# A change to a kernel

A Trainium2 kernel in raw Bass. Each change is traced through the code before it is run; then its result is given, and at the end why.

## The inputs

From the reference program:

~~~python
D_MODEL = 1024
BATCH = 1
SEQ = 256
DEPTH = 2
CHUNK = 64
Q_BLOCK = 128
PLE_DIM = 256
D_FF = 2816
CONV_DIM = 512
CONV_GROUPS = 8
CONV_K = 3
N_HEADS = 8
NOPE_DIM = 128
ROPE_DIM = 64
V_DIM = 128
Q_LORA = 384
KV_LORA = 256
ROPE_THETA = 10000.0
EPS = 1e-6
QK_DIM = NOPE_DIM + ROPE_DIM
ATTN_SCALE = QK_DIM ** -0.5
IN_SPLITS = (CONV_DIM, CONV_DIM, CONV_DIM, Q_LORA, KV_LORA, ROPE_DIM, D_MODEL, D_MODEL)
IN_COLS = sum(IN_SPLITS)
GLA_HEADS = 4
GLA_DK = D_MODEL // 2 // GLA_HEADS
GLA_DV = D_MODEL // GLA_HEADS
GLA_GATE_RANK = 16
GLA_TAU = 16.0
GLA_CHUNK = 64
NSA_HEADS = 16
NSA_GROUPS = 4
NSA_HPG = NSA_HEADS // NSA_GROUPS
NSA_HEAD_DIM = D_MODEL // NSA_HEADS
CMP_BLOCK = 32
CMP_STRIDE = 16
CMP_HIDDEN = 256
SLC_BLOCK = 64
SLC_TOP_N = 16
WINDOW = 512
ROPE_THETA_2 = 500000.0
ROT_DIM = NSA_HEAD_DIM // 4
N_EXPERTS = 16
N_EXPERT_GROUPS = 4
EXPERTS_PER_GROUP = N_EXPERTS // N_EXPERT_GROUPS
TOP_K = 2
D_FF_EXPERT = D_MODEL // 4
DN_ALPHA = (2 * DEPTH) ** 0.25
def setup_inputs(seed=0):
    out = dict(first_inputs(seed))
    for name, value in second_inputs(seed + 1).items():
        if name != "x":
            out[name + "_2"] = value
    return out
def setup_inputs(seed=0):
    import zlib
    import numpy as np
    out = dict(_drawn_inputs(seed))
    spreads = {}
    factors = {'nsa_cmp_pe_2': 2.721}
    for name, (base, spread) in spreads.items():
        noise = np.random.default_rng([zlib.crc32(name.encode()), seed]).standard_normal(out[name].shape)
        drawn = base * np.exp(spread * noise) if base else spread * noise
        out[name] = __import__('jax').numpy.asarray(drawn.astype(out[name].dtype))
    for name, factor in factors.items():
        out[name] = (out[name] * factor).astype(out[name].dtype)
    return out
~~~

## The kernel

This version passes the check below. Parts that the changes do not touch are left out, as marked.

~~~python
import math
from contextlib import ExitStack, contextmanager
import numpy as np
import concourse.bass as bass
from concourse import mybir
F32 = mybir.dt.float32
F32R = mybir.dt.float32r
BF16 = mybir.dt.bfloat16
I32 = mybir.dt.int32
ALU = mybir.AluOpType
ACT = mybir.ActivationFunctionType
AX = mybir.AxisListType
P = 128
T = 256
TT = T // P
D = 1024
KD = D // P
# ... lines 18 to 32 left out
NE, EG = 16, 4
# ... lines 34 to 37 left out
ARENA = 16 * 1024
LINE = 128
SIDE = 256
FF_TRIPS = DFF // SIDE
HB = DFF // P
# ... lines 43 to 46 left out
QUADS = 3
ROWS_OF_QUADS = QUADS * P
# ... lines 49 to 69 left out
def offsets(widths):
    at, out = 0, {}
# ... lines 72 to 115 left out
    seen = end[None, None, :] <= pos[:, :, None]
# ... lines 117 to 124 left out
    more = np.where(g[None, :, None] < g[:, None, None], SLOT * np.arange(1, SPARE + 1)[None, None], 4.0 * T)
# ... lines 126 to 154 left out
        half = ROPE // 2
# ... lines 156 to 182 left out
        for half in range(2):
# ... lines 184 to 205 left out
def small_operands(a):
# ... lines 207 to 232 left out
    put("b_router", np.broadcast_to(a["moe_b_router_2"][None], (P, NE)))
# ... lines 234 to 241 left out
class Seen:
    def __init__(self, who, per_trip):
        self.who, self.per_trip, self.count, self.loops = who, per_trip, {}, []
    def more(self, sem, n=1, tag=""):
        key = sem.name + tag
        self.count[key] = self.count.get(key, 0) + n
        return self.at(sem, tag)
    def at(self, sem, tag=""):
        key = sem.name + tag
        value = self.count.get(key, 0)
        for label, trip in self.loops:
            step = self.per_trip.get((self.who, label, key), 0)
            if step:
                value = trip * step + value
        return value
    @contextmanager
    def loop(self, engine, label, trips):
        before = dict(self.count)
# ... lines 260 to 267 left out
def two_blocks(nc, per_trip, stream, consts, masks, smalls, x_in, p_in, pos_in, out):
    n_units = stream.shape[0]
    with ExitStack() as ctx:
# ... lines 271 to 294 left out
        arena_at = (nc.sbuf_usable_end - 4 * ARENA - LINE) // 512 * 512 + LINE
        arena = nc.alloc_sbuf_tensor_at("arena", [P, ARENA], F32, offset=arena_at)
        y_at = arena_at - 2 * 4 * KD * T
        y_both = nc.alloc_sbuf_tensor_at("y_both", [P, 2, KD, T], F32R, offset=y_at)
# ... lines 299 to 304 stand in the diff
        psa = ctx.enter_context(nc.psum_tensor("psa", [P, 4, 512], F32))
        psd = ctx.enter_context(nc.psum_tensor("psd", [P, 4, 512], F32))
        def psa_of(bank):
            return psa[:, bank, :]
        def psd_of(bank):
            return psd[:, bank, :]
        def view(at, *shape):
            n = math.prod(shape)
            v = arena[:, at:at + n]
            if len(shape) == 1:
                return v
            names = "abcd"[:len(shape)]
            return v.rearrange(f"p ({' '.join(names)}) -> p {' '.join(names)}",
                               **{c: s for c, s in zip(names, shape)})
# ... lines 319 to 375 left out
        r_s, r_b, r_sel, r_tmp = (view(11264 + 32 * i, TT * NE) for i in range(4))
        r_gt, r_ge = view(11392, 128), view(11520, 128)
        r_rank, r_grp, r_win, r_den = view(11648, 32), view(11680, 8), view(11688, 8), view(11696, 2)
        r_slot, r_at = view(11712, 8), view(11720, TT)
        r_group_rank = view(11776, 8)
# ... lines 381 to 386 stand in the diff
        x_flat = [t[:].rearrange("p k t -> p (k t)") for t in (x_hi, x_lo)]
        one_hot = x_flat[0][:, 0:TT * ROWS_OF_QUADS].rearrange("p (a s) -> p a s", a=TT)
        one_hot_f = one_hot.bitcast(F32)
        one_hot_t = x_flat[1][:, 0:QUADS * T].rearrange("p (q t) -> p q t", q=QUADS)
        slots_x = view(0, KD, ROWS_OF_QUADS)
        hid = view(3072, EG, QUADS, 2 * P)
        moe_gate, moe_side = (x32[:].rearrange("p k t -> p (k t)")[:, c:c + QUADS * SIDE].rearrange(
            "p (q c) -> p q c", q=QUADS) for c in (0, QUADS * SIDE))
        token_h, token_l = (t[:].rearrange("p k t -> p (k t)").rearrange("p (a d) -> p a d", a=TT)
# ... lines 396 to 412 stand in the diff
        nsa_rows = view(4096, TT, NHEADS, 32)
        nsa_v = view(6144, 2, TT, NG, DH)
        nsa_k32 = view(9216, 2, 2, T)
# ... lines 416 to 477 left out
        dve_step = sem("dve_step")
# ... lines 479 to 492 left out
        token_out, token_hi = sem("token_out"), sem("token_hi")
        logits_out, tokens_known = sem("logits_out"), sem("tokens_known")
        scores_ready = sem("scores_ready")
        group_won, ranked, slots_known = sem("group_won"), sem("ranked"), sem("slots_known")
        gates_ready, gates_out = sem("gates_ready"), sem("gates_out")
        mix_known = sem("mix_known")
        runs_known = sem("runs_known")
# ... lines 500 to 503 left out
        gathered, slots_act, slots_dve = sem("gathered"), sem("slots_act"), sem("slots_dve")
        one_hot_turned, one_hot_copied = sem("one_hot_turned"), sem("one_hot_copied")
# ... lines 506 to 514 left out
        def scattered(tt, half):
            return scatter_banks[2 * half + tt].rearrange("p (a t) -> p a t", a=2)
# ... lines 517 to 522 left out
        def four(half, acc=psa):
            return acc[:, 2 * half:2 * half + 2, :].rearrange("p a (b t) -> p (a b) t", b=2)
        @block.sync
        def _(sp):
# ... lines 527 to 531 left out
            def fetch(at):
                s = ring[0] % SLOTS
                ring[0] += 1
                for c, landed in zip(UNIT_HALVES, (raw_full[s], raw_rest[s])):
                    sp.wait_ge(lo_done, seen.more(lo_done))
                    sp.dma_start(raw[:, s, c], stream[at, :, c]).then_inc(landed, 16)
            def experts(at, layer):
                units_before = at - MOE_UNITS * layer
                for n in range(SETS):
# ... lines 541 to 547 left out
                    for i in range(2):
                        sp.dma_start(moe_w[:, EG * place + 2 * i:EG * place + 2 * i + 2, :].rearrange("p g c -> p (g c)"),
                                     stream[at + 2 * n + i]).then_inc(set_in[place], 16)
# ... lines 551 to 613 left out
        def _(act):
# ... lines 615 to 617 left out
            def step(ins):
                ins.then_inc(act_step, 1)
                act.wait_ge(act_step, seen.more(act_step))
            def split_hi():
# ... lines 622 to 625 left out
                act.activation(w_hi[:, s, UNIT_HALVES[0]], raw[:, s, UNIT_HALVES[0]], ACT.Copy).then_inc(hi_done, 1)
                act.wait_ge(raw_rest[s], seen.more(raw_rest[s], 16))
                act.activation(w_hi[:, s, UNIT_HALVES[1]], raw[:, s, UNIT_HALVES[1]], ACT.Copy).then_inc(hi_done, 1)
            def split_x(pieces, src, hi, to=0):
                for a, b in pieces:
                    act.wait_ge(x32_ready, seen.more(x32_ready))
                    act.activation(hi[:, to + a:to + b, :], src[:, a:b, :], ACT.Copy).then_inc(xh_ready, 1)
            def operand_piece(j, gains, hi):
                act.wait_ge(norm_in, seen.more(norm_in))
                for k in (2 * j, 2 * j + 1):
                    ins = act.activation(hi[:, k, :], h[:, k, :], ACT.Copy, scale=gains[:, k:k + 1])
# ... lines 637 to 659 left out
            def token_norm(i, z, banks, split=False):
# ... lines 661 to 680 left out
                def high(j):
                    lo, hi = PIECES[j]
                    act.activation(x_hi[:, lo:hi, :], h[:, lo:hi, :], ACT.Copy).then_inc(xh_ready, 1)
# ... lines 684 to 699 left out
            def feed_forward(gains, to):
# ... lines 701 to 703 left out
                for i in range(FF_TRIPS):
                    acc = hidden_banks(i)
                    act.wait_ge(unit_done, seen.more(unit_done, tag="result"))
                    act.activation(act_gate[:], acc[:, 0:2, T:2 * T], ACT.Copy).then_inc(low_copied, 1)
# ... lines 708 to 711 left out
                    act.activation(side[:, 0, :], acc[:, 2, T:2 * T], ACT.Copy).then_inc(low_copied, 1)
                    act.wait_ge(unit_done, seen.more(unit_done, tag="result"))
                    act.activation(side[:, 1, :], acc[:, 3, T:2 * T], ACT.Copy).then_inc(low_copied, 1)
                    split_hi()
                    act.wait_ge(side_ready, seen.more(side_ready))
                    act.activation(hid_both[:, 2 * i:2 * i + 2, 0, :], side[:], ACT.Copy).then_inc(hid_hi, 1)
# ... lines 718 to 726 left out
            def moe(last):
                def tokens_hi(half):
                    for tt in range(TT):
                        act.wait_ge(token_out, seen.more(token_out))
                        act.activation(token_h[:, tt, 512 * half:512 * half + 512], token_banks[2 * half + tt],
                                       ACT.Copy).then_inc(token_hi, 1)
                def silu(i):
# ... lines 734 to 740 left out
                    act.activation(moe_gate[:, q, :], run_banks[e % 2][q][:, 0:SIDE], ACT.Silu).then_inc(moe_silu, 1)
                def hidden_copied(i):
                    act.wait_ge(moe_turned, seen.more(moe_turned))
                    act.activation(hid[:, i // QUADS, i % QUADS, :], turn_banks[i % 4], ACT.Copy).then_inc(moe_hid_copied, 1)
                def out_hi(half):
                    for q in range(QUADS):
# ... lines 747 to 750 left out
                        act.activation(y_h[:, q, 512 * half:512 * half + 512], run_banks[half][q],
                                       ACT.Copy).then_inc(moe_out_hi, 1)
                def copied(n):
                    act.wait_ge(set_in[n % PLACES], seen.more(set_in[n % PLACES], 2 * 16))
                    if n >= 2:
                        act.wait_ge(set_done, before + n - 1)
                    for i in range(2):
                        act.activation(copies[n % 2][:, 2 * i, :],
                                       moe_w[:, bass.ds(groups[i] + EG * (n % PLACES), 1), :].rearrange("p a c -> p (a c)"),
                                       ACT.Copy).then_inc(act_copied, 1)
                before = SETS if last else 0
                act.wait_ge(logits_out, seen.more(logits_out))
                act.activation(r_s, psd[:, 0, 0:TT * NE], ACT.Sigmoid).then_inc(scores_ready, 1)
                tokens_hi(0)
                tokens_hi(1)
                act.preload_act_table(ACT.Silu)
# ... lines 767 to 779 stand in the diff
                    if e < EG and behind == K_SETS - 1:
                        for i in range(QUADS * e, QUADS * e + QUADS):
                            silu(i)
                    if 0 < e <= EG and behind == 0:
# ... lines 784 to 794 left out
            def attention(items, scale, probs, probs_t):
                act.preload_act_table(ACT.Exp)
                for t in range(items + 4):
                    if 0 <= t - 2 < items:
                        act.wait_ge(t_done, seen.more(t_done))
                        act.activation(probs_t[t % 2], psd[:, t % 2, 0:384], ACT.Copy).then_inc(pt_ready, 1)
# ... lines 801 to 808 left out
                    if 0 <= t - 4:
                        i = t - 4
                        act.wait_ge(pv_done, seen.more(pv_done))
                        act.activation(y_hi[:, i, :], psd[:, 2 + i % 2, 0:T], ACT.Copy).then_inc(xh_ready, 1)
# ... lines 813 to 816 left out
            for l in range(DEPTH):
# ... lines 818 to 844 left out
                units(2, lambda j: act.activation(q_n[:, 4 * j:4 * j + 4, :], four(j), ACT.Copy).then_inc(act_evac, 1))
                units(1, lambda j: act.activation(keys_n, psd[:].rearrange("p a (b t) -> p (a b) t", b=2),
                                                  ACT.Copy).then_inc(act_evac, 1))
# ... lines 848 to 853 left out
                act.activation(x_hi[:, 6:8, :], p_all[:, bass.ds(l * 2, 2), :], ACT.Copy).then_inc(act_out, 1)
                feed_forward(gain("ple"), y_hi)
                units(2, lambda j: act.activation(g_mla[:, 4 * j:4 * j + 4, :], four(j), ACT.Copy).then_inc(gate_out, 1))
# ... lines 857 to 913 left out
            for a in range(2):
# ... lines 915 to 919 left out
                act.activation(by_block(y_hi, a)[:, :, 60:62], pe_both, ACT.Copy).then_inc(xh_ready, 1)
# ... lines 921 to 939 left out
            act.activation(nsa_pt, four(1, psd), ACT.Copy).then_inc(pt_copied, 1)
# ... lines 941 to 947 left out
            for t in range(0, items + 6, 2):
# ... lines 949 to 954 left out
                if t >= 8 and t % 4 == 0:
                    i = (t - 8) // 4
                    act.wait_ge(o_summed, seen.more(o_summed))
                    act.activation(y_hi[:, i, :], psd[:, 2 + i % 2, 0:T], ACT.Copy).then_inc(xh_ready, 1)
                if 0 <= t - 2 < items:
                    act.wait_ge(t_done, seen.more(t_done))
                    act.activation(nsa_probs_t[:, (t - 2) % 4], psd[:, 0, 0:384], ACT.Copy).then_inc(pt_ready, 1)
# ... lines 962 to 967 left out
        def _(dve):
# ... lines 969 to 971 left out
            def step(ins):
                ins.then_inc(dve_step, 1)
                dve.wait_ge(dve_step, seen.more(dve_step))
            def mark(signal):
                dve.drain().then_inc(signal, 1)
            def settle():
                dve.drain()
            def split_lo():
                s = ring[0] % SLOTS
                ring[0] += 1
                for c in UNIT_HALVES:
                    dve.wait_ge(hi_done, seen.more(hi_done))
                    dve.tensor_tensor(w_lo[:, s, c], raw[:, s, c], w_hi[:, s, c], ALU.subtract).then_inc(lo_done, 1)
            def split_lo_half(half):
                s, c = ring[0] % SLOTS, UNIT_HALVES[half]
                dve.wait_ge(hi_done, seen.more(hi_done))
                dve.tensor_tensor(w_lo[:, s, c], raw[:, s, c], w_hi[:, s, c], ALU.subtract).then_inc(lo_done, 1)
                ring[0] += half
            def split_x(pieces, src, hi, lo, to=0):
                for a, b in pieces:
                    dve.wait_ge(xh_ready, seen.more(xh_ready))
                    dve.tensor_tensor(lo[:, to + a:to + b, :], src[:, a:b, :], hi[:, to + a:to + b, :],
                                      ALU.subtract).then_inc(x_ready, 1)
# ... lines 995 to 1012 left out
            def token_norm(i, z, banks, chunks, split=False):
# ... lines 1014 to 1020 left out
                for tt in range(TT):
                    dve.tensor_scalar(normal(tt, 0), z(tt, 0), tok_mv[:, tt, 0:1], tok_rstd[:, tt:tt + 1],
                                      ALU.subtract, ALU.mult).then_inc(first_normal, 1)
# ... lines 1024 to 1055 left out
            def feed_forward(gains, to):
# ... lines 1057 to 1059 left out
                for i in range(FF_TRIPS):
# ... lines 1061 to 1076 left out
                    dve.tensor_tensor(hid_both[:, k, 1, :], side[:], hid_both[:, k, 0, :], ALU.subtract).then_inc(hid_ready, 1)
                def output(b):
                    if b < KD - 1:
                        dve.wait_ge(bank_done, seen.more(bank_done))
                    else:
                        dve.wait_ge(unit_done, seen.at(unit_done, "result"))
# ... lines 1083 to 1107 left out
            def attention(items, scale, probs):
                for t in range(items + 5):
                    if 0 <= t - 5:
                        i = t - 5
                        dve.wait_ge(xh_ready, seen.more(xh_ready))
                        dve.tensor_tensor(y_lo[:, i, :], psd[:, 2 + i % 2, 0:T], y_hi[:, i, :],
                                          ALU.subtract).then_inc(o_done, 1)
# ... lines 1115 to 1141 left out
            for l in range(DEPTH):
# ... lines 1143 to 1258 left out
                dve.tensor_tensor(x_lo[:, 6:8, :], p_all[:, bass.ds(l * 2, 2), :], x_hi[:, 6:8, :],
                                  ALU.subtract).then_inc(x_ready, 1)
# ... lines 1261 to 1322 left out
            dve.tensor_tensor(gla_t.rearrange(by_chunk, c=CHUNK),
                              b_c[:, :, CHUNK - 1:CHUNK].broadcast_to([P, n_c, CHUNK]), b_c,
                              ALU.subtract).then_inc(for_act, 1)
# ... lines 1326 to 1343 left out
            settle()
# ... lines 1345 to 1376 left out
            def two_heads_normed(half):
                settle()
# ... lines 1379 to 1398 left out
            def beats(score, n_x, rank):
                def at(t, mine):
                    v = t[:, 0:n_x * EG].rearrange("p (x e) -> p x e", e=EG)
                    v = v.unsqueeze(3) if mine else v.unsqueeze(2)
                    return v.broadcast_to([P, n_x, EG, EG])
                full = slice(0, n_x * EG * EG)
                gt, ge = (t[:, full].rearrange("p (x j i) -> p x j i", j=EG, i=EG) for t in (r_gt, r_ge))
                dve.tensor_tensor(ge, at(score, False), at(score, True), ALU.is_ge)
                step(dve.tensor_tensor(gt, at(score, False), at(score, True), ALU.is_gt))
# ... lines 1408 to 1410 left out
                step(dve.tensor_reduce(rank, r_gt[:, full].rearrange("p (x i) -> p x i", i=EG), AX.X, ALU.add))
            def moe(last):
                by_token = "p (a e) -> p a e"
                x_e = "p (x e) -> p x e"
                def tokens_lo(half):
                    c = slice(512 * half, 512 * half + 512)
                    for tt in range(TT):
                        dve.wait_ge(token_hi, seen.more(token_hi))
                        ins = dve.tensor_tensor(token_l[:, tt, c], token_banks[2 * half + tt],
                                                token_h[:, tt, c].bitcast(F32), ALU.subtract)
                    return ins
                def hidden(i):
# ... lines 1423 to 1426 left out
                    dve.scalar_tensor_tensor(moe_side[:, q, :], moe_gate[:, q, :], slot_gates[:, q, e:e + 1],
                                             run_banks[e % 2][q][:, SIDE:2 * SIDE], ALU.mult, ALU.mult).then_inc(moe_hid, 1)
                def copied(n):
                    dve.wait_ge(set_in[n % PLACES], seen.more(set_in[n % PLACES], 2 * 16))
                    if n >= 2:
                        dve.wait_ge(set_done, (SETS if last else 0) + n - 1)
                    for i in range(2):
                        dve.tensor_copy(copies[n % 2][:, 2 * i + 1, :],
                                        moe_w[:, bass.ds(groups[i] + EG * (n % PLACES), 1), :].rearrange(
                                            "p a c -> p (a c)")).then_inc(dve_copied, 1)
                def out_lo(half):
                    c = slice(512 * half, 512 * half + 512)
                    for q in range(QUADS):
                        dve.wait_ge(moe_out_hi, seen.more(moe_out_hi))
                        dve.tensor_tensor(y_l[:, q, c], run_banks[half][q], y_h[:, q, c].bitcast(F32),
                                          ALU.subtract).then_inc(moe_out_lo, 1)
                def moments(half):
                    for tt in range(TT):
                        dve.wait_ge(z_done, seen.more(z_done))
                        moments_of([(tt, scatter_banks[2 * half + tt])], half)
                dve.wait_ge(scores_ready, seen.more(scores_ready))
                bias = small("b_router").unsqueeze(1).broadcast_to([P, TT, NE])
                step(dve.tensor_tensor(r_b.rearrange(by_token, a=TT), r_s.rearrange(by_token, a=TT), bias, ALU.add))
                beats(r_b, TT * NE // EG, r_rank)
                step(dve.scalar_tensor_tensor(r_tmp, r_rank, 2.0, r_b, ALU.is_lt, ALU.mult))
                step(dve.tensor_reduce(r_grp, r_tmp.rearrange(x_e, e=EG), AX.X, ALU.add))
                beats(r_grp, TT, r_group_rank)
                step(dve.tensor_scalar(r_win, r_group_rank, 1.0, None, ALU.is_lt))
                dve.sem_inc(group_won, 1)
                win = r_win.rearrange(by_token, a=TT)
                step(dve.tensor_tensor(r_place, const("places").rearrange("p (n g) -> p n g", n=2).unsqueeze(2).broadcast_to(
# ... lines 1458 to 1464 stand in the diff
                                  in_group.unsqueeze(1).unsqueeze(3).broadcast_to([P, EG, EG, SPARE]),
                                  const("more").rearrange("p (g f m) -> p g f m", g=EG, f=EG), ALU.is_gt)
                step(dve.tensor_tensor(r_slot, rank, r_win, ALU.mult))
                dve.tensor_reduce(r_spare, r_more, AX.X, ALU.add)
                step(dve.tensor_reduce(r_at, r_slot.rearrange(by_token, a=TT), AX.X, ALU.add))
# ... lines 1470 to 1472 left out
                step(dve.tensor_reduce(r_offset, r_far, AX.X, ALU.add))
                step(dve.scalar_tensor_tensor(r_offset, r_at, float(SLOT), r_offset, ALU.is_ge, ALU.mult))
                step(dve.tensor_tensor(r_at, r_near, r_offset, ALU.add))
                dve.wait_ge(ids_ready, seen.more(ids_ready))
# ... lines 1477 to 1482 stand in the diff
                dve.tensor_copy(run_group, r_group).then_inc(runs_known, 1)
                tokens_lo(1).then_inc(tokens_known, 1)
# ... lines 1485 to 1490 stand in the diff
                step(dve.tensor_tensor(r_sel, r_sel, r_s, ALU.mult))
                step(dve.tensor_reduce(r_den, r_sel.rearrange(by_token, a=TT), AX.X, ALU.add))
# ... lines 1493 to 1503 stand in the diff
                    e, behind = divmod(n - 1, K_SETS)
                    if e < EG and behind == K_SETS - 1:
                        for i in range(QUADS * e, QUADS * e + QUADS):
# ... lines 1507 to 1517 left out
            token_norm(1, scattered, turn_rest, 2, split=True)
# ... lines 1519 to 1531 left out
            def block_low(a):
                dve.wait_ge(xh_ready, seen.more(xh_ready))
                for i0 in (0, 8):
                    lo, hi = (by_block(part, a)[:, i0:i0 + 8, 0:60].rearrange("p i (c g) -> p i c g", g=NG)
                              for part in (y_lo, y_hi))
                    dve.tensor_tensor(lo, block_tokens(a, i0), hi, ALU.subtract)
                dve.tensor_tensor(by_block(y_lo, a)[:, :, 60:62], pe_both, by_block(y_hi, a)[:, :, 60:62],
                                  ALU.subtract).then_inc(x_ready, 1)
# ... lines 1540 to 1615 left out
            step(dve.tensor_reduce(top, rows_s, AX.X, ALU.max))
            dve.tensor_tensor(rows_s, rows_s, top.unsqueeze(2).broadcast_to([P, nrow, 16]),
                              ALU.subtract).then_inc(for_act, 1)
            rope_keys(0, nsa_ks, pair(3))
            dve.wait_ge(act_out, seen.more(act_out))
            step(dve.tensor_reduce(total, rows_p, AX.X, ALU.add))
# ... lines 1622 to 1632 left out
            def nsa_maximum(t):
                dve.wait_ge(s_done, seen.more(s_done))
                dve.tensor_reduce(nsa_top[:, t % 4, 0:1], psa[:, t % 4, 0:P], AX.X, ALU.max, negate=True)
# ... lines 1636 to 1644 left out
            for t in range(0, items + 6, 2):
# ... lines 1646 to 1657 left out
                if t >= 8 and t % 4 == 0:
                    i = (t - 8) // 4
                    dve.wait_ge(xh_ready, seen.more(xh_ready))
                    dve.tensor_tensor(y_lo[:, i, :], psd[:, 2 + i % 2, 0:T], y_hi[:, i, :],
                                      ALU.subtract).then_inc(o_done, 1)
# ... lines 1663 to 1668 left out
        def _(pe):
# ... lines 1670 to 1678 left out
            def settle(leave=0):
                while len(pending) > leave:
                    signal = pending.pop(0)
                    pe.wait_ge(signal, seen.more(signal))
            def product(out, w, x, first, last, weights_move=False):
                (wh, wl), (xh, xl) = w, x
                for n, (a, b) in enumerate(((wh, xh), (wh, xl), (wl, xh))):
                    lhs, rhs = (b, a) if weights_move else (a, b)
                    ins = pe.matmul(out, lhs, rhs, start=first and n == 0, stop=last and n == 2,
                                    skip_group_check=True)
# ... lines 1689 to 1734 left out
            def keep_warm(n, bank):
                for _ in range(n):
                    pe.matmul(bank, zero[:, 0:P], zero[:], start=True, stop=True, skip_group_check=True)
            def residual(out, tt, ks, first=False):
                for n, k in enumerate(ks):
                    pe.matmul(out[:, n * P:n * P + P], h[:, k, tt * P:tt * P + P], ident,
                              start=first and n == 0, stop=False, is_transpose=True, skip_group_check=True)
# ... lines 1742 to 1767 left out
            def feed_forward(operand=x):
                def gate_up(acc, part, waits=()):
                    def high(j, ks):
                        for k in ks:
                            pe.matmul(acc[:, 2 * part + j, :], parts(s, (2 * k + j) * P, (2 * k + j + 1) * P)[0],
                                      operand[2][:, :, k, :], start=k == 0, stop=False, skip_group_check=True)
                    def low(j, ks):
                        for k in ks:
                            ins = pe.matmul(acc[:, 2 * part + j, 0:T], parts(s, (2 * k + j) * P, (2 * k + j + 1) * P)[1],
                                            operand[0][:, k, :], start=False, stop=k == KD - 1, skip_group_check=True)
# ... lines 1778 to 1789 left out
                scaled, made = seen.at(gate_scaled), seen.at(side_ready)
# ... lines 1791 to 1801 left out
                hid_before = seen.at(hid_ready)
                for u in range(FF_TRIPS):
                    s = take()
                    first, after = PER_UNIT * u, PER_UNIT * u + PER_UNIT
                    for b in range(first // HB, (after - 1) // HB + 1):
                        out = output_bank(b)
                        here = range(max(first, b * HB), min(after, b * HB + HB))
                        for place in here:
                            k, at = place - b * HB, place - first
# ... lines 1811 to 1815 left out
                            pe.matmul(out, parts(s, at * P, at * P + P)[0], hid_both[:, k], start=k == 0, stop=False,
                                      skip_group_check=True)
                        for place in here:
                            k, at = place - b * HB, place - first
                            ins = pe.matmul(out[:, 0:T], parts(s, at * P, at * P + P)[1], hid_both[:, k, 0, :],
                                            start=False, stop=k == HB - 1, skip_group_check=True)
# ... lines 1822 to 1828 left out
            def moe():
                tri, w = const("earlier"), small("w_router").rearrange("p (k e) -> p k e", k=KD)
                for j, piece in enumerate(PIECES):
                    ready = (even_normed, odd_normed)[j % 2]
                    pe.wait_ge(ready, seen.more(ready))
                    for k in range(*piece):
                        for tt in range(TT):
                            ins = pe.matmul(psd[:, 0, tt * NE:tt * NE + NE], h[:, k, tt * P:tt * P + P], w[:, k, :],
                                            start=k == 0 and tt == 0, stop=k == KD - 1, skip_group_check=True)
# ... lines 1838 to 1844 left out
                keep_warm(4, psa_of(2))
                pe.wait_ge(group_won, seen.more(group_won))
                n = TT * EG
                pe.matmul(psa[:, 1, 0:n], tri, r_win, start=True, stop=False, skip_group_check=True)
                pe.matmul(psa[:, 1, EG:n], ones, r_win[:, 0:EG], start=False, stop=False, skip_group_check=True)
                for tt in range(TT):
                    ins = pe.matmul(psa[:, 1, n:n + EG], ones, r_win[:, tt * EG:tt * EG + EG], start=False, stop=tt == 1,
                                    skip_group_check=True)
                ins.then_inc(ranked, 1)
# ... lines 1854 to 1871 stand in the diff
                    sets[0] += 1
                    pe.wait_ge(set_in[n % PLACES], seen.more(set_in[n % PLACES], 2 * 16))
                    return n
# ... lines 1875 to 1884 left out
                def by_runs(n, q, out, x_of, first, last):
# ... lines 1886 to 1888 left out
                    for k in range(2):
                        for j in range(4):
                            ins = pe.matmul(out[SLOT * j:SLOT * j + SLOT, :], x_of(k, j), weights_of(n, q, j, k),
                                            start=first and k == 0, stop=last and k == 1, skip_group_check=True)
                    return ins
                def gate_up(e, m, behind=None):
                    n = take_set()
                    if e == 0:
# ... lines 1897 to 1902 stand in the diff
                        if q == QUADS - 1:
                            ins.then_inc(set_done, 1)
                        elif m == K_SETS - 1:
# ... lines 1906 to 1908 left out
                def turn(i):
                    pe.wait_ge(moe_hid, seen.more(moe_hid))
                    if i == 0:
                        pe.wait_ge(one_hot_copied, seen.more(one_hot_copied))
                    if i >= 2:
                        pe.wait_ge(moe_hid_copied, copied + i - 1)
# ... lines 1915 to 1917 left out
                def down(half, e, behind=None):
                    n = take_set()
                    for q in range(QUADS):
                        if half == 0:
                            pe.wait_ge(moe_hid_copied, copied + QUADS * e + q + 1)
                        ins = by_runs(n, q, run_banks[half][q],
# ... lines 1924 to 1931 left out
                def scatter(piece, q):
                    half, tt = piece // 2, piece % 2
                    for y_part in (y_h, y_l):
                        ins = pe.matmul(scatter_banks[piece], one_hot_t[:, q, tt * P:tt * P + P],
                                        y_part[:, q, 512 * half:512 * half + 512],
                                        start=False, stop=q == QUADS - 1 and y_part is y_l, skip_group_check=True)
                    return ins
                copied = seen.at(moe_hid_copied)
                gate_up(0, 0)
                pe.wait_ge(slots_act, seen.at(slots_act) + K_SETS - 1)
                pe.wait_ge(slots_dve, seen.at(slots_dve) + K_SETS - 1)
# ... lines 1943 to 1953 stand in the diff
                ins.then_inc(one_hot_turned, 1)
                for e in range(EG):
                    for m in range(K_SETS):
# ... lines 1957 to 1962 left out
                for e in range(EG):
                    down(1, e)
                    if e == 0:
                        pe.wait_ge(moe_out_lo, seen.more(moe_out_lo, QUADS))
                        for piece in range(4):
                            residual(scatter_banks[piece], piece % 2, range(4 * (piece // 2), 4 * (piece // 2) + 4),
# ... lines 1969 to 1980 left out
            def diagonal(out, mask):
                by_tile = "p (x c) -> p x c"
                pe.matmul(out.rearrange(by_tile, c=P)[:, 0:3:2, :], ident_bf[:],
                          mask_bf[:, mask * 384:mask * 384 + 384].rearrange(by_tile, c=P)[:, 0:3:2, :], start=True,
                          stop=False, skip_group_check=True)
            def attention(items, mask, scores, lhs_v, probs, probs_t, meanwhile):
                def score(t):
                    out = psa[:, (t + 2) % 4, 0:384]
                    diagonal(out, mask)
                    for tt in range(TT):
                        keys = P * (tt + 1)
                        terms = scores(t, tt, keys)
                        for n, (a, b) in enumerate(terms):
                            ins = pe.matmul(out[:, P * tt:P * tt + keys], a, b, start=False,
                                            stop=tt == 1 and n == len(terms) - 1, skip_group_check=True)
# ... lines 1996 to 2001 left out
                def weigh(t):
# ... lines 2003 to 2007 left out
                    pe.matmul(out, v0, probs_t[t % 2][:, 0:T], start=True, stop=False, skip_group_check=True)
                    pe.matmul(out[:, P:T], v1, probs_t[t % 2][:, T:384], start=False, stop=True,
                              skip_group_check=True).then_inc(pv_done, 1)
                for t in range(items + 3):
                    if t < items:
                        score(t)
                    if t == 2:
                        settle()
# ... lines 2016 to 2022 left out
            keep_warm(44, psa_of(2))
            seen.more(norm_in, 4)
            seen.more(sq_ready)
            for l in range(DEPTH):
# ... lines 2027 to 2038 left out
                settle(1)
# ... lines 2040 to 2042 left out
                settle(2)
                columns([block_of(b, psd) for b in range(KD)], 2, y)
                pending.append(act_evac)
                settle(1)
# ... lines 2047 to 2058 left out
                settle(1)
# ... lines 2060 to 2078 left out
                settle()
# ... lines 2080 to 2084 left out
                pe.wait_ge(norm_in, seen.at(norm_in) - 2)
# ... lines 2086 to 2101 left out
            for k in range(KD):
                part = slice(LOW * (k % 4), LOW * (k % 4) + LOW)
                ins = pe.matmul(psd[part, 0, 0:T], w_low[:, k, :], h[:, k, :], start=k < 4, stop=k >= 4,
                                skip_group_check=True)
# ... lines 2106 to 2168 left out
            for i in range(GH):
                for dv in range(2):
                    v0 = i * GDV + dv * P
                    for tt in range(TT):
                        pe.matmul(psa[:, i, dv * T + tt * P:dv * T + tt * P + P], gla_v[:, tt, v0:v0 + P],
                                  gla_scores[:, 2 * i + tt, :], start=dv == 0 and tt == 0, stop=False,
                                  skip_group_check=True)
# ... lines 2176 to 2389 left out
~~~

## The check

Each version is built for the chip and then run in the instruction-level simulator with its race detector on. The run must end, and the outputs must be finite and agree with the reference within bounds. A version can fail by a data race, a semaphore race, a deadlock, NaN or inf, wrong values, a read of memory that it has not written, or a refusal by the build. The simulator fills memory that was never written with NaN and refuses most reads of bytes that still belong to an earlier tile.

## Change 1, to the kernel above

~~~diff
--- before.py
+++ after.py
@@ -299,6 +299,7 @@
         y_hi, y_lo = y_both[:, 0], y_both[:, 1]
         moe_w = nc.alloc_sbuf_tensor_at("moe_w", [P, PLACES * EG, UNIT // 2], F32, offset=raw_at)
         y_parts = nc.alloc_sbuf_tensor_at("y_parts", [P, 2, QUADS, D], F32R, offset=arena_at + 4 * 6144)
+        own_parts = nc.alloc_sbuf_tensor_at("own_parts", [P, TT, 2, EG], F32R, offset=arena_at + 4 * 12008)
         copies = [nc.alloc_sbuf_tensor_at("copies_even", [P, 4, UNIT // 2], F32, offset=arena_at + 4 * 12288),
                   nc.alloc_sbuf_tensor_at("copies_odd", [P, 4, UNIT // 2], F32, offset=y_at)]
         hid_both = nc.alloc_sbuf_tensor_at("hid_both", [P, HB, 2, T], F32R, offset=arena_at)
@@ -381,6 +382,7 @@
         r_more, r_spare = view(11808, EG, EG * SPARE), view(11920, EG)
         r_far, r_offset = view(11924, TT, EG + 1), view(11936, TT)
         r_place, r_near = view(11940, 2, TT, EG), view(11956, TT)
+        r_own = view(12000, TT, EG)
         r_upto_tile, r_group = view(11960, SPARE, EG - 1), view(11984, SPARE)
         run_group = view(11992, SPARE).bitcast(I32)
         slot_gates = view(11744, QUADS, EG)
@@ -396,17 +398,17 @@
                             for t in (y_hi, y_lo))
         y_h, y_l = y_parts[:, 0], y_parts[:, 1]
         token_banks = [psd_of(1), psd_of(2), psd_of(3), psa_of(3)]
-        gather_banks = [psd_of(0), psd_of(1), psa_of(0), psd_of(2), psa_of(2), psd_of(3), psa_of(3), psa_of(1)]
-        run_banks = [[psd_of(0), psd_of(1), psa_of(0)], [psd_of(2), psd_of(3), psa_of(1)]]
+        gather_banks = [psd_of(0), psa_of(0), psa_of(1), psa_of(2), psd_of(1), psd_of(2), psd_of(3), psa_of(3)]
+        run_banks = [[psd_of(0), psa_of(0), psa_of(1)], [psd_of(1), psd_of(2), psd_of(3)]]
         turn_banks = [psa_of(2)[:, 0:T], psa_of(3)[:, 0:T], psa_of(2)[:, T:2 * T], psa_of(3)[:, T:2 * T]]
-        scatter_banks = [psd_of(0), psd_of(1), psa_of(0), psa_of(2)]
+        scatter_banks = [psd_of(0), psa_of(0), psa_of(1), psa_of(2)]
         n_tok = x32[:].rearrange("p k t -> p (k t)").rearrange("p (a d) -> p a d", a=TT)
         parts_bn = stats[:, 0:48].rearrange("p (a j s) -> p a j s", a=TT, s=6)
         tok_mv = stats[:, 48:52].rearrange("p (a s) -> p a s", s=2)
         tok_rstd, tok_shift = stats[:, 52:54], stats[:, 54:56]
         rms_by_token = stats[:, 56:58]
         turn_psd = [psd_of(b) for b in range(4)]
-        turn_rest = [psd_of(2), psd_of(3), psa_of(1), psa_of(3)]
+        turn_rest = [psd_of(1), psd_of(2), psd_of(3), psa_of(3)]
         nsa_q = view(0, KD, T)
         nsa_ks = view(2048, 2, 2, T)
         nsa_kw = view(3072, 2, 2, T)
@@ -767,13 +769,14 @@
                 for k in range(0, KD, 2):
                     act.wait_ge(gathered, seen.more(gathered, 1 if k == 0 else 2))
                     act.activation(slots_x[:, k, :], gather_banks[k][:, 0:ROWS_OF_QUADS], ACT.Copy).then_inc(slots_act, 1)
+                    if k == 0:
+                        act.wait_ge(runs_known, seen.more(runs_known))
+                        groups = [act.value_load(run_group[0:1, d:d + 1], min_val=0, max_val=EG - 1) for d in (3, 5)]
+                        copied(0)
                 act.wait_ge(gathered, seen.more(gathered))
-                act.wait_ge(runs_known, seen.more(runs_known))
-                groups = [act.value_load(run_group[0:1, d:d + 1], min_val=0, max_val=EG - 1) for d in (3, 5)]
-                copied(0)
                 act.wait_ge(one_hot_turned, seen.more(one_hot_turned))
                 act.activation(one_hot_t[:, 0:2, :], psa[:, 3, :].rearrange("p (q t) -> p q t", q=2), ACT.Copy)
-                act.activation(one_hot_t[:, 2, :], psa[:, 1, 0:T], ACT.Copy).then_inc(one_hot_copied, 1)
+                act.activation(one_hot_t[:, 2, :], psa[:, 2, T:2 * T], ACT.Copy).then_inc(one_hot_copied, 1)
                 for n in range(1, SETS):
                     copied(n)
                     e, behind = divmod(n - 1, K_SETS)
@@ -1458,7 +1461,6 @@
                     [P, 2, TT, EG]), win.unsqueeze(1).broadcast_to([P, 2, TT, EG]), ALU.mult))
                 dve.tensor_reduce(r_near, r_place[:, 0], AX.X, ALU.add)
                 step(dve.tensor_reduce(r_far[:, :, EG:EG + 1].rearrange("p a e -> p (a e)"), r_place[:, 1], AX.X, ALU.add))
-                tokens_lo(0)
                 dve.wait_ge(ranked, seen.more(ranked))
                 rank, in_group = psa[:, 1, 0:TT * EG], psa[:, 1, TT * EG:TT * EG + EG]
                 dve.tensor_tensor(r_more.rearrange("p g (f m) -> p g f m", f=EG),
@@ -1477,6 +1479,7 @@
                 for tt in range(TT):
                     ins = dve.tensor_scalar(one_hot[:, tt, :], slot_ids.rearrange("p q s -> p (q s)"), r_at[:, tt:tt + 1], None, ALU.is_equal)
                 ins.then_inc(slots_known, 1)
+                tokens_lo(0).then_inc(tokens_known, 1)
                 step(dve.tensor_tensor(r_upto_tile, const("spare").rearrange("p (d g) -> p d g", g=EG - 1),
                                        r_spare[:, 1:EG].unsqueeze(1).broadcast_to([P, SPARE, EG - 1]), ALU.is_ge))
                 step(dve.tensor_reduce(r_group, r_upto_tile, AX.X, ALU.add))
@@ -1485,6 +1488,10 @@
                 for k in range(1, KD, 2):
                     dve.wait_ge(gathered, seen.more(gathered, 2))
                     dve.tensor_copy(slots_x[:, k, :], gather_banks[k][:, 0:ROWS_OF_QUADS]).then_inc(slots_dve, 1)
+                    if k == 1:
+                        dve.wait_ge(runs_known, seen.more(runs_known))
+                        groups = [dve.value_load(run_group[0:1, d:d + 1], min_val=0, max_val=EG - 1) for d in (4, 6)]
+                        copied(0)
                 step(dve.tensor_scalar(r_sel, r_rank, 2.0, None, ALU.is_lt))
                 step(dve.tensor_tensor(r_sel.rearrange(x_e, e=EG), r_sel.rearrange(x_e, e=EG),
                                        r_win.unsqueeze(2).broadcast_to([P, TT * EG, EG]), ALU.mult))
@@ -1493,11 +1500,14 @@
                 step(dve.reciprocal(r_den, r_den))
                 dve.scalar_tensor_tensor(r_tmp.rearrange(by_token, a=TT), r_sel.rearrange(by_token, a=TT), 1.0 / ALPHA,
                                          r_den.unsqueeze(2).broadcast_to([P, TT, NE]), ALU.mult,
-                                         ALU.mult).then_inc(gates_ready, 1)
-                groups = [dve.value_load(run_group[0:1, d:d + 1], min_val=0, max_val=EG - 1) for d in (4, 6)]
-                copied(0)
+                                         ALU.mult)
+                settle()
+                step(dve.tensor_reduce(r_own, r_tmp.rearrange("p (a g e) -> p a e g", a=TT, g=EG), AX.X, ALU.add))
+                step(dve.tensor_copy(own_parts[:, :, 0], r_own))
+                dve.tensor_tensor(own_parts[:, :, 1], r_own, own_parts[:, :, 0].bitcast(F32),
+                                  ALU.subtract).then_inc(gates_ready, 1)
                 dve.wait_ge(gates_out, seen.more(gates_out))
-                step(dve.tensor_reduce(slot_gates, psa[:, 2, 0:QUADS * NE].rearrange("p (q g e) -> p q e g", g=EG, e=EG),
+                step(dve.tensor_reduce(slot_gates, psa[:, 2, 0:QUADS * 2 * EG].rearrange("p (q i e) -> p q e i", i=2, e=EG),
                                        AX.X, ALU.add))
                 for n in range(1, SETS):
                     copied(n)
@@ -1854,18 +1864,27 @@
                 token = (token_h, token_l)
                 keep_warm(6, psa_of(2))
                 pe.wait_ge(slots_known, seen.more(slots_known))
-                for k in range(KD):
-                    if k == KD // 2:
+                def gather(k, i):
+                    for tt in range(TT):
+                        ins = pe.matmul(gather_banks[k][:, 0:ROWS_OF_QUADS], token[i][:, tt, k * P:k * P + P],
+                                        one_hot[:, tt, :], start=tt == 0 and i == 0, stop=tt == 1 and i == 1,
+                                        skip_group_check=True)
+                    return ins
+                for half in range(2):
+                    if half == 0:
+                        pe.wait_ge(token_hi, seen.more(token_hi, TT))
+                        for k in range(4):
+                            gather(k, 0)
+                        seen.more(token_hi, TT)
+                    pe.wait_ge(tokens_known, seen.more(tokens_known))
+                    for k in range(4 * half, 4 * half + 4):
+                        if half == 1:
+                            gather(k, 0)
+                        gather(k, 1).then_inc(gathered, 1)
+                    if half == 0:
                         pe.wait_ge(runs_known, seen.more(runs_known))
                         first_group = [pe.value_load(run_group[0:1, d:d + 1], min_val=0, max_val=EG - 1)
                                        for d in range(QUADS)]
-                        pe.wait_ge(tokens_known, seen.more(tokens_known))
-                    for tt in range(TT):
-                        for i in range(2):
-                            ins = pe.matmul(gather_banks[k][:, 0:ROWS_OF_QUADS], token[i][:, tt, k * P:k * P + P],
-                                            one_hot[:, tt, :], start=tt == 0 and i == 0, stop=tt == 1 and i == 1,
-                                            skip_group_check=True)
-                    ins.then_inc(gathered, 1)
                 sets = [0]
                 def take_set():
                     n = sets[0]
@@ -1897,6 +1916,8 @@
                         pe.wait_ge(slots_act, seen.more(slots_act))
                         pe.wait_ge(slots_dve, seen.more(slots_dve))
                     for q in range(QUADS):
+                        if e == 0 and m == 0 and q == 2:
+                            pe.wait_ge(slots_act, seen.at(slots_act) + 1)
                         ins = by_runs(n, q, run_banks[e % 2][q],
                                       lambda k, j: slots_x[:, 2 * m + k, P * q + SLOT * j:P * q + SLOT * j + SLOT],
                                       m == 0, m == K_SETS - 1)
@@ -1943,11 +1964,11 @@
                 pe.wait_ge(gates_ready, seen.more(gates_ready))
                 for q in range(QUADS):
                     for tt in range(TT):
-                        ins = pe.matmul(psa[:, 2, q * NE:q * NE + NE], one_hot_f[:, tt, q * P:q * P + P],
-                                        r_tmp[:, tt * NE:tt * NE + NE], start=q == 0 and tt == 0, stop=tt == 1,
-                                        skip_group_check=True)
+                        ins = pe.matmul(psa[:, 2, 2 * EG * q:2 * EG * q + 2 * EG], one_hot[:, tt, q * P:q * P + P],
+                                        own_parts[:, tt].rearrange("p i e -> p (i e)"),
+                                        start=q == 0 and tt == 0, stop=tt == 1, skip_group_check=True)
                 ins.then_inc(gates_out, 1)
-                turned_to = [psa[:, 3, 0:T], psa[:, 3, T:2 * T], psa[:, 1, 0:T]]
+                turned_to = [psa[:, 3, 0:T], psa[:, 3, T:2 * T], psa[:, 2, T:2 * T]]
                 for q in range(QUADS):
                     for tt in range(TT):
                         ins = pe.transpose(turned_to[q][:, tt * P:tt * P + P], one_hot_f[:, tt, q * P:q * P + P], ident)
~~~

### Trace

1. Hunks in order.
 - H1: new `own_parts` [P,2,2,4] F32R at arena word 12008.
 - H2: `r_own` at word 12000, 8 words.
 - H3: `gather_banks`, `run_banks`, `scatter_banks` and `turn_rest` are permuted.
 - H4: ACT waits `runs_known`, loads groups 3 and 5 and runs `copied(0)` after k=0. It now reads the third turned one-hot from `psa[:, 2, T:2*T]`.
 - H5/H6: DVE's `tokens_lo(0)` moves behind `slots_known` and now increments `tokens_known`.
 - H7: DVE loads groups 4 and 6 and runs `copied(0)` after k=1.
 - H8: gates are reduced over groups, split high/low, and `gates_ready` moves. The read of bank psa2 becomes 24 columns.
 - H9: PE gathers by halves, with waits on `token_hi` and on `tokens_known` twice.
 - H10: extra `slots_act` wait at q=2.
 - H11: gate matmuls use `one_hot` and `own_parts`. The third transpose target moves from psa1 to psa2 columns 256..511.

2. Space for the new names. `r_more` spans 11808..11920, so 16*SPARE=112 and SPARE=7. `run_group` is 11992..11999, `r_own` is 12000..12008, `own_parts` is 12008..12024 and `copies_even` starts at 12288. The three do not overlap. `y_parts` covers 6144..12288, so `own_parts` lies inside `y_l`, as the other router scratch does. `y_l` is written by `out_lo`, behind `moe_out_hi`, long after the gate matmuls. Closed on the printed names.

3. Gate values. `r_tmp` is written, then `settle()` drains DVE before the `r_own` reduce, which is wrapped in `step`. `"p (a g e) -> p a e g"` with axis X sums over g. Only the winning group is nonzero, so each e keeps its gate. The high part is copied under `step`, and the low part is `r_own` minus high. The last write increments `gates_ready`. Both operands on PE are F32R. The output is 8 columns for each q at 0, 8 and 16. `start` at q=0, tt=0 clears the bank's bits. Columns of q=1 and q=2 are first overwritten by tt=0, then added to by tt=1, as the Trainium skill's PSUM page describes. The final reduce `"p (q i e) -> p q e i"` sums high and low. The values are right.

4. Can the gather read tokens too early? `tokens_hi(0)` gives `token_hi` +2. PE waits base+2, then reads `token_h` columns 0..511 for k=0..3. The second `seen.more(token_hi, TT)` keeps the book at +4 for the next layer. `tokens_lo(0)` gives `tokens_known` base+1 and `tokens_lo(1)` gives base+2. PE takes them in that order, and only DVE increments. `one_hot` is behind `slots_known`. Closed.

5. Gather banks. k=0..3 write psd0, psa0, psa1, psa2.
 - psd0 logits were read by the Sigmoid ahead of `scores_ready`.
 - psa1 holds `rank` and `in_group`, both read by DVE before `slots_known`.
 - psa2 only had `keep_warm` from PE.
 - Token banks of half 0 are psd1 and psd2, untouched until half 1, which waits base+2.
 - k=4..7 write psd1, psd2, psd3, psa3. By base+2 both DVE token subtractions are done, and these waited on ACT's copies.
 
 Each bank has one group: high tt=0 with start, high tt=1, low tt=0, low tt=1 with stop. No second start falls in between.

6. Counts of `gathered`. PE increments in order k=0..7. ACT waits 1, 3, 5, 7 and then 8. DVE waits 2, 4, 6, 8. `slots_act` and `slots_dve` reach 4 each.

7. Do the early `copied(0)` calls hang? ACT at k=0 needs `runs_known`, which DVE raises before its own gather loop and after `tokens_lo(0)`, fed by ACT's earlier `tokens_hi(0)`. DVE's own `runs_known` wait follows its own increment. `set_in[0]` needs the SP loads. Their waits are left out, so nothing is claimed for them. Groups 3, 5 go to rows 0, 2 and groups 4, 6 to rows 1, 3, as before. No printed cycle exists.

8. First `gate_up(0, 0)` writes `run_banks[0]` = psd0, psa0, psa1. After `slots_act` base+1 and `slots_dve` base+1, k=0 (psd0) and k=1 (psa0) have been read. psa1 held k=2, ACT's second copy. The added line waits `seen.at(slots_act) + 1` = base+2 before q=2. Closed by that line. `run_banks[1]` = psd1, psd2, psd3 is used only after `slots_act` and `slots_dve` reach base+4.

9. Gate matmuls into psa2: gather k=3 there was read by DVE, covered by `slots_dve` base+4. psa3 held k=7, also covered.

10. Transposes. After `ins.then_inc(gates_out, 1)`, PE runs straight into `turned_to = [psa[:, 3, 0:T], psa[:, 3, T:2 * T], psa[:, 2, T:2 * T]]`. For q=0 and q=1 four transposes go to psa3. For q=2 two transposes go to psa bank 2, columns 256..383 and 384..511. Meanwhile DVE does `dve.wait_ge(gates_out, ...)` and then the reduce that reads `psa[:, 2, 0:QUADS * 2 * EG]`, columns 0..23 of the same bank, all 128 partitions. Is there an edge from that read to the q=2 transposes? Between `gates_out` and the transposes no wait is printed, and the hunk joins directly to `ins.then_inc(one_hot_turned, 1)`. DVE's next signal from behind the read is needed only later. So PE's write and DVE's read share bank and quadrants with nothing between them.

11. Do disjoint columns save it? The Trainium skill's PSUM page says TensorE writing and VectorE reading one bank and quadrant at once is a `PSUM_COLLISION`, also at disjoint columns, and tells authors to guard by bank and quadrant. Four transposes ahead of q=2 give DVE a head start, but that is timing, not an order. Before the change the third target was psa1, a different bank from the gates. The kernel elsewhere keeps to banks: `turn(2)` writes the upper half of psa2 and waits `copied + i - 1`, the copy out of the lower half, which byte overlap alone would not require.

12. A second pair: ACT waits `one_hot_turned` and reads psa2 columns 256..511 while DVE's reduce of columns 0..23 is ordered only behind `gates_out`. Two readers of one bank also collide by that page. This has the same root.

13. Later banks. `turn(0)` writes psa2 after `moe_hid`, whose instruction uses `slot_gates`, so the reduce is done. Residuals go to psd0, psa0, psa1, psa2 after `moe_out_lo` counts QUADS, so `run_banks[0]` has been emptied. `down(1, e)` uses psd1, psd2, psd3, disjoint from these. `turn_rest` is the complement of `scatter_banks`. Consistent.

14. Weighing: counts, values, starts and lifetimes hold on the printed lines. The one open place is the q=2 transposes into psa bank 2 against DVE's gate reduce in that bank, missing an order on every schedule. The remaining doubt is whether the detector judges unordered accesses by bank or only by bytes or by actual timing. The expected failure is a PSUM bank conflict reported as a data race.

Verdict before the run: it fails with a data race (chance of passing: 36 in 100).

### Result

The version failed with a data race.

~~~text
PsumBankConflict: PSUM bank conflict (core 0): DVE READ(psa) and the earlier PE WRITE(psa) both use PSUM bank 2, partitions 0-31, and nothing orders them: the earlier instruction is PE instruction #8808 and engine DVE is only synchronized with PE instructions through #8802.
Prior Instruction I-16523 :  PE Matmult out=[dt.float32@psa_set+1408:[[2048, 128], [1, 128]]] in=[dt.float32@cst_set:[[1496, 128], [1, 128]], dt.float32@x_both_set+640:[[4096, 128], [1, 128]]] start_tensor_calc=True stop_tensor_calc=True is_transpose=True tile_size=(128, 128) tile_position=(0, 0)  update:S[one_hot_turned]++1
Current Instruction I-6073 : DVE TensorReduce wait:S[gates_out]>=1 out=[dt.float32@arena_49_set+11744:[[16384, 128], [1, 12]]] in=[dt.float32@psa_set+1024:[[2048, 128], [8, 3], [1, 4], [4, 2]]] op=AluOpType.add axis=AxisListType.X  update:S[dve_step]++1
~~~

## Trying a fix

Step 10 found it. The message's PE write at `psa_set+1408` is bank 2, column 384: the last of six transposes, #8808, where DVE's `gates_out` wait covers only #8802. Step 12's read pair shares the root. This repair puts DVE's gate read before the q=2 transposes; a signal does so without claiming a bank whose later users stand partly in left-out lines.

~~~diff
--- before.py
+++ after.py
@@ -498,4 +498,5 @@
         group_won, ranked, slots_known = sem("group_won"), sem("ranked"), sem("slots_known")
         gates_ready, gates_out = sem("gates_ready"), sem("gates_out")
+        gates_read = sem("gates_read")
         mix_known = sem("mix_known")
         runs_known = sem("runs_known")
@@ -1510,4 +1511,5 @@
                 step(dve.tensor_reduce(slot_gates, psa[:, 2, 0:QUADS * 2 * EG].rearrange("p (q i e) -> p q e i", i=2, e=EG),
                                        AX.X, ALU.add))
+                dve.sem_inc(gates_read, 1)
                 for n in range(1, SETS):
                     copied(n)
@@ -1971,4 +1973,6 @@
                 turned_to = [psa[:, 3, 0:T], psa[:, 3, T:2 * T], psa[:, 2, T:2 * T]]
                 for q in range(QUADS):
+                    if q == QUADS - 1:
+                        pe.wait_ge(gates_read, seen.more(gates_read))
                     for tt in range(TT):
                         ins = pe.transpose(turned_to[q][:, tt * P:tt * P + P], one_hot_f[:, tt, q * P:q * P + P], ident)
~~~

`step` waits for the reduce to finish before DVE raises `gates_read`, and PE takes that count before its first q=2 transpose. ACT reads the upper half only behind `one_hot_turned`, so both pairs are ordered. DVE needs only `gates_out`, which PE has already raised, so no cycle arises. The pattern matches `group_won`. Risks are one more semaphore, its book across layers, and a later bank conflict in left-out lines that the first fault hid. Chance of passing: 82 in 100.

The patched version passed the check.

The run confirms that the `gates_read` order suffices in the simulator; the patched version was not run on a chip. It tested the three hunks together. The patch cures the fault: DVE's read now comes before PE's q=2 transposes, and so before ACT's copy of that bank. It gives up the overlap of the reduce with those two transposes and with what PE issues behind them. A `run_banks[1]` bank as third target might avoid the wait, but its reuse rests partly on left-out lines.

## Why change 1 failed

The deciding rule comes from the message and from the Trainium skill's PSUM page: accesses by two engines to one bank and quadrant need an order, even at disjoint columns. Before the change the same unordered sequence was harmless, because the third target was psa bank 1, away from the gate sums. On a chip an overlap raises `PSUM_COLLISION` and can corrupt the DVE read. No run here shows whether the two would overlap on a chip.

The trace in hindsight. Step 10 decided it. The result settles the doubt in step 14: disjoint columns were still reported, so the detector judges by bank. Step 12's second pair, ACT's copy against DVE's reduce, is not named by the message. The patched version orders it too, through `gates_read` and then `one_hot_turned`. Step 7 left the SP loads open because their waits are left out; the patched version ran to its end, so they caused no deadlock there.

To carry over. When a change moves a PSUM target into another bank, list every other engine's access around it to that bank in the same 32-partition quadrants, and find what orders each pair, directly or through a chain of waits, even where the columns are disjoint.
